# A change to a kernel

A Trainium2 kernel in raw Bass. Each change is traced through the code before it is run; then its result is given, and at the end why.

## The inputs

From the reference program:

~~~python
D_MODEL = 1024
BATCH = 1
SEQ = 512
DEPTH = 1
EPS = 1e-6
A_HEAD_DIM = 64
A_HEADS_PER_GROUP = 4
A_GROUPS = ((128, 1), (512, 4), (2048, 16))
A_HEADS = A_HEADS_PER_GROUP * len(A_GROUPS)
A_WIDTH = A_HEADS * A_HEAD_DIM
A_OUT = A_HEADS_PER_GROUP * A_HEAD_DIM
A_ROT_DIM = A_HEAD_DIM // 4
A_ROPE_THETA = 500000.0
B_HEADS = 8
B_NOPE = 64
B_ROPE = 32
B_QK = B_NOPE + B_ROPE
B_V = 64
B_Q_RANK = 512
B_KV_RANK = 256
B_ROPE_THETA = 10000.0
B_BLOCK = 128
B_OUT = B_HEADS * B_V
D_FF = 4 * D_MODEL
IN_A = 3 * A_WIDTH
IN_B = B_Q_RANK + B_KV_RANK + B_ROPE
IN_G = 2 * D_MODEL
IN_TOTAL = IN_A + IN_B + IN_G
CHUNK = 64
Q_BLOCK = 128
NEG_BIG = -1e30
EXP_CLIP = 60.0
D_MIX = D_MODEL
N_MIXERS = 4
GROUP_W = D_MIX // N_MIXERS
S5_CH = 16
S5_GROUPS = GROUP_W // S5_CH
S5_STATE = 64
S5_DT_MIN = 1e-3
S5_DT_MAX = 1e-1
HG_HEADS = 4
HG_DH = GROUP_W // HG_HEADS
FOX_HEADS = 4
FOX_DH = GROUP_W // FOX_HEADS
ML_HEADS = 4
ML_DH = GROUP_W // ML_HEADS
ML_CONV = 4
F32 = jnp.float32
def setup_inputs(seed=0):
    out = dict(first_inputs(seed))
    for name, value in second_inputs(seed + 1).items():
        if name != "x":
            out[name + "_2"] = value
    return out
def setup_inputs(seed=0):
    import zlib
    import numpy as np
    out = dict(_drawn_inputs(seed))
    spreads = {}
    factors = {'b_gate': 7.981,
     's5_lambda_re_2': 64.0,
     's5_c_re_2': 2.726,
     'mix_gain_2': 5.301,
     'ln_mix_pre_2': 3.481,
     'ln_mix_post_2': 4.694,
     'ln_ffn_pre_2': 4.369,
     'ln_ffn_post_2': 22.994,
     's5_b_re_2': 2.791,
     's5_b_im_2': 2.947,
     's5_c_im_2': 5.696}
    for name, (base, spread) in spreads.items():
        noise = np.random.default_rng([zlib.crc32(name.encode()), seed]).standard_normal(out[name].shape)
        drawn = base * np.exp(spread * noise) if base else spread * noise
        out[name] = jnp.asarray(drawn.astype(out[name].dtype))
    for name, factor in factors.items():
        out[name] = (out[name] * factor).astype(out[name].dtype)
    return out
~~~

## The kernel

This version passes the check below. Parts that the changes do not touch are left out, as marked.

~~~python
from contextlib import ExitStack
import numpy as np
import concourse.bass as bass
from concourse import mybir
ALU = mybir.AluOpType
ACT = mybir.ActivationFunctionType
AX = mybir.AxisListType
F32 = mybir.dt.float32
BF16 = mybir.dt.bfloat16
F32R = mybir.dt.float32r
P = 128
S = 512
T = S // P
D = 1024
KD = D // P
EPS = 1e-6
KB = 1024
DH = 64
# ... lines 19 to 21 left out
B_HEADS = 8
B_QK = 96
# ... lines 24 to 42 left out
    def __init__(self, sem):
        self.sem = sem
        self.base = 0
# ... lines 46 to 48 left out
    def __init__(self, hi, lo):
        self.hi, self.lo = hi, lo
# ... lines 51 to 83 left out
    def sig(name):
        if name not in k.sems:
            k.sems[name] = Signal(ctx.enter_context(nc.semaphore(name)))
        return k.sems[name]
    k.sig = sig
# ... lines 89 to 100 left out
    def __init__(self, src, at=0, per=1, row=0):
        self.src, self.at, self.per, self.row = src, at, per, row
class Weights:
    def __init__(self, pieces, before):
        self.pieces = pieces
        self.n = sum(p.src.shape[1] if p.per == 1 else p.per * p.src.shape[2] for p in pieces)
        self.landed = before + 16 * len(pieces)
def add_weights(k, *pieces):
    g = len(k.chunks)
    before = k.chunks[g - SLOTS].landed if g >= SLOTS else 0
    k.chunks.append(Weights(pieces, before))
def columns_of(d, name, chunks, per, width, a, b, beside=None):
# ... lines 113 to 194 left out
    def __init__(self, eng, signal):
        self.eng, self.s = eng, signal
# ... lines 197 to 201 left out
    def __init__(self, k, at):
        self.k = k
        self.gain = k.sb("op_gain", at[0], [P, D])
        self.xn = k.sb("op_xn", at[1], [P, 2, D])
        self.junk = k.sb("op_junk", at[2], [P, D])
        self.poles_act, self.poles_dve = s5_poles(k)
        self.ms, self.rs, self.half = k.stat[:, 0:2 * T], k.stat[:, 2 * T:3 * T], k.stat[:, 3 * T:3 * T + 1]
        (self.cols_in, self.ident_in, self.spread, self.gained, self.sumsq, self.mean, self.root, self.scaled, self.turned,
         self.high, self.low, self.low_pool) = (k.sig("op_" + n) for n in (
             "cols", "ident", "spread", "gained", "sumsq", "mean", "root", "scaled", "turned", "high", "low", "low_pool"))
    def banks(self, t):
        return [self.k.pb[4 + t % 2 * 2 + c] for c in range(2)]
    def sync(self, sp):
        k, d = self.k, self.k.d
        for t in range(T):
            sp.dma_start(k.h[:, t, :], d["x"][t * P:(t + 1) * P, :]).then_inc(k.x_in[t].sem, 16)
        issue_chunks(k, sp, SLOTS)
        consts = ((k.identb[:, :], "identb"), (k.mask_band[:, :], "mask_band"),
                  (k.mask_d4[:, :], "mask_d4"), (k.mask_d16[:, :], "mask_d16"),
                  (k.mask_row[:, :], "mask_row"), (k.mask_col[:, :], "mask_col"),
                  (k.mask_lev[:, :, :], "mask_lev"), (k.ropeA[:, :, :, :], "ropeA"),
                  (k.ropeB[:, :, :], "ropeB"))
        for dst, name in consts:
            sp.dma_start(dst, d[name]).then_inc(k.c_in.sem, 16)
        sp.wait_ge(k.c_in.sem, 16 * len(consts))
# ... lines 227 to 338 left out
        k.sig(n) for n in ("norm_sumsq", "norm_root", "norm_scaled", "norm_turned", "norm_evac_act", "norm_evac_dve"))
# ... lines 340 to 401 left out
def stage_gemm(k, steps, evac, owner=None, act_each=None, dve_each=None, dve_tail=None, pool=None,
               needs=(), closing=None, opening=None, begun=0, sync=None, ahead=LEAD, pe_tail=None):
    nc = k.nc
    done, free_act, free_dve = (k.sig(n) for n in ("gemm_done", "gemm_free_act", "gemm_free_dve"))
# ... lines 406 to 409 left out
    end = chunks[-1] + 1
# ... lines 411 to 512 left out
    free_act.base, free_dve.base = a, v
# ... lines 514 to 520 left out
    def __init__(self, k, steps, evac, rounds):
        self.k, self.steps, self.evac, self.rounds, self.steps_on_pe = k, steps, evac, rounds, rounds
        self.done, self.free = k.sig("beside_done"), k.sig("beside_free")
        note_freed(k, steps, self.done)
        self.first, self.end = steps[0][0], steps[-1][0] + 1
        self.units = [(i, u) for i in range(len(steps)) for u in range(2)]
# ... lines 527 to 530 left out
    def sync(self, sp):
        issue_chunks(self.k, sp, self.end + SLOTS)
# ... lines 533 to 567 left out
class LatentNorms:
    def __init__(self, k, qc, kvc, kb_junk):
        self.k = k
        self.parts = [(qc[:, :, :], 512, k.stat[:, 0:T], k.stat[:, T:2 * T]),
                      (kvc[:, :, :], 256, k.stat[:, 2 * T:3 * T], k.stat[:, 3 * T:4 * T])]
        self.half = k.stat[:, 4 * T:5 * T]
        self.junk = k.sb("norm_junk", kb_junk, [P, 512])
        self.sq, self.mean, self.root = (k.sig("norm_" + n) for n in ("sumsq", "mean", "root"))
# ... lines 576 to 598 left out
class GatesAndTurns:
    early = True
    def __init__(self, k, steps, evac, turns, order, rounds):
        self.k, self.steps, self.evac, self.turns, self.order, self.rounds = k, steps, evac, turns, order, rounds
        self.steps_on_pe = max(rounds) + 1
        self.done, self.free = k.sig("beside_done"), k.sig("beside_free")
        self.turned, self.high, self.low = (k.sig("norm_" + n) for n in ("turned", "evac_act", "evac_dve"))
        note_freed(k, steps, self.done)
        self.first, self.end = steps[0][0], steps[-1][0] + 1
        self.place = {x: n for n, x in enumerate(order)}
    def bank(self, x):
        return self.k.pb[6 + self.place[x] % 2]
# ... lines 611 to 617 stand in the diff
    def pool(self, pool):
        pass
    def unit(self, pe, kind, n, half):
        k, x = self.k, (kind, n)
# ... lines 622 to 647 left out
    def keep(self, act, r):
        for kind, n, half in self.rounds.get(r, ()):
            if kind == "turn":
                _, f, dst, gain = self.turns[n]
                act.wait_ge(self.turned.sem, self.turned.base + n + 1)
                self.k.nc.scalar.mul(dst.hi[:, f, :], self.bank((kind, n))[:, :], gain).then_inc(self.high.sem, 1)
# ... lines 654 to 656 left out
        for kind, n, half in self.rounds.get(r, ()):
# ... lines 658 to 666 left out
        for kind, n, half in self.rounds.get(r, ()):
            if kind == "gate" and half and (n % 2 or n == 14):
                split(self.k, eng, min(self.steps[n][0] + 1 + LEAD, self.end + LEAD))
    def next_tiles(self, pe, exps):
        pe.wait_ge(*exps)
        pe.wait_ge(self.low.sem, self.low.base + 4)
        wait_chunk(self.k, pe, self.up[0][0])
        for _, _, out, pairs, first, last in self.up:
            products(self.k, out, pairs, first, last).then_inc(self.k.sig("gemm_done").sem, 1)
# ... lines 676 to 680 left out
def stage_attention(k, batches, scale, bufs_kb, sums_kept=False, beside=None, paired=False):
    nc = k.nc
    nb = len(batches)
    scored, negmax, expd, turned, ev_act, ev_dve, mixed, out_free = (
        k.sig(n) for n in ("att_scored", "att_negmax", "att_exp", "att_turned", "att_ptT_act", "att_ptT_dve",
                           "att_mixed", "att_out"))
# ... lines 687 to 689 left out
    ns = max(len(b["segs"]) for b in batches)
    mx = k.sb(f"mx{k.att_n}", bufs_kb + 8, [P, nb, ns])
    nm = k.sb(f"nm{k.att_n}", bufs_kb + 8.5, [P, nb, ns])
# ... lines 693 to 704 stand in the diff
            def scores(i):
                b = batches[i]
                if i >= 2:
                    pe.wait_ge(expd.sem, expd.base + i - 1)
                for (c0, c1), parts in zip(b["segs"], b["scores"]):
                    for m, (a, r, lo, hi, *row) in enumerate(parts):
# ... lines 711 to 714 left out
            def scores_of_pair(i):
                if i:
                    pe.wait_ge(expd.sem, expd.base + i)
# ... lines 718 to 727 left out
            def turn(i):
                b = batches[i]
                pe.wait_ge(expd.sem, expd.base + i + 1)
# ... lines 731 to 736 left out
            def mix(i):
# ... lines 738 to 740 left out
                if i >= 2:
                    pe.wait_ge(out_free.sem, out_free.base + i - 1)
# ... lines 743 to 762 left out
            if paired and beside.early:
                beside.next_tiles(pe, (expd.sem, expd.base + nb))
# ... lines 765 to 785 left out
        def _(act):
            def exponentials(i):
# ... lines 788 to 795 left out
                e.then_inc(expd.sem, 1)
            for i in range(0, nb + 1, 2) if paired and beside.early else ():
                beside.keep(act, i - 2)
                beside.keep(act, i - 1)
                if i < nb:
                    exponentials(i)
# ... lines 802 to 807 stand in the diff
                if i < nb:
# ... lines 809 to 811 left out
                if i < nb:
# ... lines 813 to 827 left out
        def _(dve):
# ... lines 829 to 840 left out
            def normalise(j):
                b = batches[j]
                m = len(b["segs"])
                dve.wait_ge(expd.sem, expd.base + j + 1)
                link(nc.vector.reciprocal(li[:, j, 0:m], ls[:, j, 0:m]))
                dve.wait_ge(mixed.sem, mixed.base + j + 1)
                if m == 1:
                    nc.vector.tensor_scalar(b["out"], k.pb[4 + j % 2][:, 0:DH], li[:, j, 0:1], None,
                                            ALU.mult).then_inc(out_free.sem, 1)
                else:
                    nc.vector.tensor_tensor(
                        b["out"], k.pb[4 + j % 2][:, 0:m * DH].rearrange("p (m e) -> p m e", m=m),
                        li[:, j, 0:m].unsqueeze(2).to_broadcast([P, m, DH]), ALU.mult).then_inc(out_free.sem, 1)
            for i in range(0, nb + 2, 2) if paired else ():
                if beside.early:
                    beside.lows(dve, i - 2)
                    beside.lows(dve, i - 1)
                if i < nb:
                    maximum(i)
                    maximum(i + 1)
# ... lines 861 to 866 stand in the diff
                        beside.dve(dve, i + 1)
# ... lines 868 to 870 left out
                if i < nb:
# ... lines 872 to 891 left out
def latent_scores(k, qT, kT, n):
    t, h = n // 2 % T, 2 * (n // (2 * T)) + n % 2
    k.nc.tensor.matmul(k.pb[4 + n % 4][:, :], qT[0:B_QK, h, t * P:(t + 1) * P], kT[0:B_QK, h, :],
                       start=True, stop=True).then_inc(k.sig("att_scored").sem, 1)
def stage_latent_attention(k, qT, kT, v, oT, sync, after):
    nc = k.nc
    nb, steps, scale = T * B_HEADS, T * B_HEADS // 2, B_QK ** -0.5
    probs = k.sb("mla_probs", 185, [P, 4, S])
    probsT = k.sb("mla_probsT", 195, [P, 4, S])
    mx, nm, ls, li = (k.sb("mla_" + n, 193 + i / 4, [P, nb]) for i, n in enumerate(("max", "negmax", "sum", "inverse")))
    scored, negmax, expd, scaled, turned, copied, mixed, high, low = (
# ... lines 903 to 905 left out
    with nc.Block() as block:
# ... lines 907 to 910 left out
        def _(pe):
# ... lines 912 to 917 stand in the diff
                if n >= 2:
# ... lines 919 to 923 left out
            def mix(s):
# ... lines 925 to 947 left out
                products(k, out, pairs, True, True).then_inc(k.sig("gemm_done").sem, 1)
        @block.scalar
        def _(act):
            def exponential(n):
# ... lines 952 to 954 left out
                nc.scalar.activation(probs[:, n % 4, :], SCORES[n % 4][:, :], ACT.Exp, bias=nm[:, n:n + 1], scale=scale,
                                     accum_out=ls[:, n:n + 1]).then_inc(expd.sem, 1)
# ... lines 957 to 1017 left out
def stage_turn(k, items, before=None, sync=None, norms=None, gates=None, begun=0, pe_tail=None):
# ... lines 1019 to 1083 left out
    ev_act.base, ev_dve.base = a, v
# ... lines 1085 to 1094 left out
    def __init__(self, k, tag, g, lhs, phases, gain_name, at, pre=None, part=None, needs=None, out=None, aside=None,
                 ahead=None, lead=None):
        self.k, self.first, self.lhs, self.phases, self.pre = k, g, lhs, phases, pre
        self.end = g + 2 * len(phases)
        self.lead = lead
        self.part, self.needs, self.out, self.aside = part, needs or {}, out, aside
        self.ahead, self.ahead_done = ahead or ((), None)
# ... lines 1102 to 1129 left out
    def sync(self, sp, after=None):
# ... lines 1131 to 1327 left out
        def add(t):
            dve.wait_ge(self.root.sem, self.root.base + per * t + 1)
            for c in range(2):
                h = k.h[:, t, self.cols(c)]
                dve.wait_ge(self.scaled.sem, self.scaled.base + 2 * t + c + 1)
                v.scalar_tensor_tensor(out=h, in0=self.z[:, self.cols(c)], scalar=self.rs[:, t:t + 1], in1=h,
                                       op0=ALU.mult, op1=ALU.add).then_inc(self.added.sem, 1)
# ... lines 1335 to 1413 left out
def gemm(k, g, kt, per, tiles, j, banks=range(8)):
    steps = []
    for k0 in range(0, kt, per):
        k1 = min(k0 + per, kt)
        for n, (m, cols, lhs, rhs, (c0, width, row)) in enumerate(tiles):
            pairs = []
            for f in range(k0, k1):
                w = slot(k, g, (f - k0) * row + c0, (f - k0) * row + c0 + width)
                pairs.append((lhs(f) if lhs else w, rhs(f) if rhs else w))
            steps.append((g, j + n, k.pb[banks[(j + n) % len(banks)]][0:m, 0:cols], pairs, k0 == 0, k1 == kt))
        g += 1
    return steps, j + len(tiles), g
# ... lines 1426 to 1431 left out
def first_block(k):
# ... lines 1433 to 1438 left out
    kpe = k.sb("kpe", 152, [P, T, 32])
    kpT = k.sb("kpT", 185, [32, S])
    gates = k.sb("gates", 152.5, [P, 16, S])
    steps, dst, j = [], [], 0
# ... lines 1443 to 1459 left out
    stage_gemm(k, steps, evac_a, opening=opening, act_each=opening.poles("act"), dve_each=opening.poles("dve"), ahead=1)
# ... lines 1461 to 1465 left out
    items = [([qk[:, g_, t, f * P:(f + 1) * P] for t in range(T)], P, qk[:, g_, :, f * P:(f + 1) * P], None, T if g_ else 0)
# ... lines 1467 to 1474 left out
    steps, j = [], 0
# ... lines 1476 to 1485 left out
    rounds = {0: (2,), 2: (3, 4), 4: (5,), 6: (6, 7), 8: (8,)}
    rounds = {r: [("gate", n, half) for n in ns for half in range(2)] for r, ns in rounds.items()}
    rounds.update({10 + 2 * n: [("gate", 9 + n, 0), ("gate", 9 + n, 1)] + ([("turn", n, 0)] if n < 6 else [])
                   for n in range(7)})
    beside = GatesAndTurns(k, steps, evac_gates, turns, order, rounds)
    norms = LatentNorms(k, qc, kvc, 195)
    stage_turn(k, items, rope_a, sync=beside.sync_begun, norms=norms, gates=beside)
    norms.close()
    oA = k.sb("oA", 195, [P, 3, T, 260])
    batches = []
    for grp, pair, t in [(grp, pair, None) for grp in (1, 2) for pair in range(2)] + [
            (0, pair, t) for pair in range(2) for t in range(T)]:
        for h in (2 * pair, 2 * pair + 1):
# ... lines 1499 to 1508 left out
            else:
# ... lines 1510 to 1512 left out
                batches.append(dict(
                    segs=[(0, w)],
                    scores=[[(q[:, t, :], kk[:, a:b, :], 0, w),
                             (k.identb[:, :], k.mask_band[:, m0:m0 + w], 0, w)]],
# ... lines 1517 to 1526 stand in the diff
        s, j, g = gemm(k, g, 4, 4, uq, j)
        steps += s
    s, j, g = gemm(k, g, 2, 2, token_tiles(lambda perm, f, t: kvcT[:, f, t * P:(t + 1) * P],
# ... lines 1530 to 1533 left out
    def evac_b(who, eng, j, ps):
        t, half = j % 4, (j // 4) % 2
        if j < 8:
            return scaled(who, qB[:, t, half * 4:half * 4 + 4, :].rearrange("p h e -> p (h e)"), ps, norms.root_of(0, t))
# ... lines 1538 to 1544 stand in the diff
    def turn_outputs(pe, release):
        pe.wait_ge(mix.ready.sem, mix.ready.base + 5)
        for f, (srcs, *_) in enumerate(items[0:2]):
# ... lines 1548 to 1554 stand in the diff
    k.gain_rows = k.d["scratch"][0].rearrange("s n -> (s n)")[0:3 * D].rearrange("(i n) -> i n", i=3)
    def keep_rows(sp):
        sp.dma_start(k.gain_rows.rearrange("i (f e) -> (i f) e", e=P), rows[:, 0:P]).then_inc(k.rows_kept.sem, 16)
        sp.wait_ge(k.rows_kept.sem, 16)
    qTb = k.sb("qTb", 104, [P, 8, S])
    kTb = k.sb("kTb", 120, [P, 8, S])
    items.append(([k.cols[:, pre:pre + 24]] * T, 24, rows[:, :], None))
# ... lines 1562 to 1568 stand in the diff
    mixT = k.split("mixT", 16, [P, KD, S], 32)
    ga, gb = k.sb("gated_a", 185, [P, KD, S]), k.sb("gated_b", 104, [P, 2, S])
    steps, j = [], 0
    s, j, g = gemm(k, g, 2, 2, feature_tiles(mixAT, range(0, D, P), D), j)
# ... lines 1573 to 1577 left out
    free, summed, high, ended = k.sig("gemm_free_dve"), k.sig("gated_sum"), k.sig("gated_high"), k.sig("gated_low")
# ... lines 1579 to 1589 left out
    def add(pool):
        for f in range(KD):
            pool.wait_ge(free.sem, free.base + KD + f + 1)
            nc.gpsimd.tensor_tensor(ga[:, f, :], ga[:, f, :], gb[:, f % 2, :], ALU.add).then_inc(summed.sem, 1)
    def split_sum(act, j):
        if j < 2 * KD:
            nc.scalar.activation(gates[:, j, :], gates[:, j, :], ACT.Sigmoid).then_inc(gate_made.sem, 1)
# ... lines 1597 to 1600 left out
    def last_low(dve):
        low(dve, KD - 2)
        low(dve, KD - 1).then_inc(ended.sem, 1)
    k.s5_in = S5Inputs(k)
    begun, _, _ = gemm(k, g + 4, KD, 8, feature_tiles(k.xT, (0, P), 2 * P), 0)
    closing = Closing(k, "mix1", g, lambda f, t: mixT[:, f, t * P:(t + 1) * P], FULL_DEPTH, "norm_mix_post",
                      (108, 112, 116, 128, 120), pre=0, aside=k.s5_in, ahead=(begun, k.sig("gemm_done")),
                      needs={(0, 0): (free.sem, free.base + KD + 6), (1, 0): (ended.sem, ended.base + 1)})
    stage_gemm(k, steps, gated, lambda j: "dve", act_each=split_sum, dve_tail=last_low, pool=add, closing=closing,
               begun=len(after[0:3]))
# ... lines 1611 to 1620 left out
    steps, j, needs, tile = [], 0, {}, []
    for part in range(MLP1_PARTS):
# ... lines 1623 to 1631 left out
        tile += [("up", part, f) for f in range(H)]
# ... lines 1633 to 1641 left out
    up = [i for i, x in enumerate(tile) if x[0] == "up"]
    taken = k.sig("gemm_free_dve").base
    begun2, _, _ = gemm(k, g + 4, KD, 8, feature_tiles(k.xT, (0, P), 2 * P), 0, range(4))
    closing = Closing(k, "mlp1", g, lambda f, t: hid[:, f, t * P:(t + 1) * P], FULL_DEPTH, "norm_mlp_post",
                      (152, 120, 124, 156, 104), pre=1, part=y, ahead=(begun2, k.sig("proj2_done")),
                      needs={(0, 0): (k.sig("gemm_free_dve").sem, taken + up[-5] + 1),
                             (1, 0): (k.sig("gemm_free_dve").sem, taken + up[-1] + 1)})
    def evac_ff(who, eng, j, ps):
        kind, part, f = tile[j]
# ... lines 1651 to 1662 left out
    stage_gemm(k, steps, evac_ff, lambda j: "both" if tile[j][0] == "up" else "dve", needs=needs,
               pool=s5_powers(k, er, ei, 166), closing=closing, begun=len(begun))
    k.g = closing.end
    k.s5_powers = er, ei
# ... lines 1667 to 1675 stand in the diff
        self.oc, self.t2 = k.sb("oc", 185, [P, T, 256]), k.sb("combtmp", 189, [P, T, 256])
        self.w3, self.mxw, self.sumw = (k.sb("w3", 193, [P, 3, T, 4]), k.sb("mxw", 193.25, [P, T, 4]),
                                        k.sb("sumw", 193.5, [P, T, 4]))
# ... lines 1679 to 1702 stand in the diff
            v.tensor_tensor(oA[:, 0, :, 256 + 2 * pair:258 + 2 * pair], a, b, ALU.subtract).then_inc(self.ready.sem, 1)
    def rope_key(self, dve):
        link, kpe = Chain(dve, self.k.sig("dve_chain")), self.kpe
        cos, sin = self.k.ropeB[:, :, 0:16], self.k.ropeB[:, :, 16:32]
        link(rotate(self.k, dve, kpe[:, :, 0:16], kpe[:, :, 16:32], cos, sin, [self.tmpk[:, i] for i in range(4)]))
        link(self.k.nc.vector.tensor_copy(self.kB[:, :, :, DH:96], kpe[:, :, :].unsqueeze(2).to_broadcast([P, T, 8, 32])))
    def weights(self, dve):
        v = self.k.nc.vector
        link = Chain(dve, self.k.sig("dve_chain"))
        dve.wait_ge(self.back.sem, 32)
        ls = [s[:, :, 256:260] for s in self.sources()]
        link(v.tensor_tensor(self.mxw[:, :, :], ls[0], ls[1], ALU.max))
        link(v.tensor_tensor(self.mxw[:, :, :], self.mxw[:, :, :], ls[2], ALU.max))
        for i in range(3):
            v.tensor_tensor(self.w3[:, i], ls[i], self.mxw[:, :, :], ALU.subtract).then_inc(self.done.sem, 1)
# ... lines 1718 to 1728 left out
    def add(self, dve, i):
        v, oc, t2 = self.k.nc.vector, self.oc, self.t2
        link = Chain(dve, self.k.sig("dve_chain"))
        dst = (oc if i == 0 else t2)[:, :, :].rearrange("p t (h e) -> p t h e", h=4)
        link(v.tensor_tensor(dst, self.sources()[i][:, :, 0:256].rearrange("p t (h e) -> p t h e", h=4),
                             self.w3[:, i].unsqueeze(3).to_broadcast([P, T, 4, DH]), ALU.mult))
        if i == 1:
            link(v.tensor_tensor(oc[:, :, :], oc[:, :, :], t2[:, :, :], ALU.add))
        elif i == 2:
            v.tensor_tensor(oc[:, :, :], oc[:, :, :], t2[:, :, :], ALU.add).then_inc(self.ready.sem, 1)
            dve.wait_ge(self.ready.sem, self.ready.base + 5)
    def rope_query(self, dve):
        k, qB = self.k, self.qB
        dve.wait_ge(self.evac_act.sem, self.evac_base + 4)
        cos, sin = k.ropeB[:, :, 0:16], k.ropeB[:, :, 16:32]
        Chain(dve, k.sig("dve_chain"))(rotate(
# ... lines 1745 to 1773 stand in the diff
    fm = k.sb("fm", 104, [P, 14, S])
# ... lines 1775 to 1787 left out
    end = stage_recurrent(k, side)
    begun, _, _ = gemm(k, g + 4, KD, 8, feature_tiles(k.xT, (0, P), 2 * P), 0)
    closing = Closing(k, "mix2", g, end.operand, FULL_DEPTH, "ln_mix_post_2", (176, 142, 150, 180, 196), pre=2, lead=end,
                      ahead=(begun, k.sig("gemm_done")))
# ... lines 1792 to 1796 left out
    steps, j, needs, tile, n = [], 0, {}, [], 0
    for part, tiles in enumerate(FF2_PARTS):
# ... lines 1799 to 1816 left out
    def evac_glu(who, eng, j, ps):
        kind, n, f = tile[j]
# ... lines 1819 to 1832 left out
        if j < len(tile) and tile[j][0] == "up":
# ... lines 1834 to 1836 left out
        if j and tile[j - 1][0] == "up":
# ... lines 1838 to 1896 left out
    def __init__(self, k):
        self.k = k
        self.br, self.bi = k.sb("s5_b_re", 166, [P, 8, 32]), k.sb("s5_b_im", 167, [P, 8, 32])
        self.bb = k.sb("s5_bb", 168, [P, 2, 8, 32])
        self.bt = k.sb("s5_bt", 170, [P, 2, 8, 32])
        self.bT = k.sb("s5_bT", 160, [P, 2, 2, P])
        self.cT = k.sb("s5_cT", 162, [P, 3, 8, 32])
        self.p_in, self.scaled, self.turned = (k.sig(n) for n in ("s5_in", "s5_scaled", "s5_turned"))
# ... lines 1905 to 1968 left out
def stage_proj2(k, g):
# ... lines 1970 to 1979 left out
    done, copied = k.sig("proj2_done"), k.sig("proj2_copied")
    steps, j, first = [], 0, g
# ... lines 1982 to 1992 left out
    n_tiles, end = j, g
# ... lines 1994 to 1999 left out
    gates = k.hg_gates
# ... lines 2001 to 2021 left out
    with nc.Block() as block:
# ... lines 2023 to 2028 left out
        def _(pe):
            def inject(*units):
                if units[0] == 0:
                    pe.wait_ge(copied.sem, copied.base + 2)
                else:
                    pe.wait_ge(taken.sem, taken.base + units[0])
                for c in range(2):
                    for n in units:
                        q = 32 * (n % 4)
                        mm = nc.tensor.matmul(BU[n][c][:, :], bT[q:q + 32, c, n // 4, :], uT[q:q + 32, n // 4, :],
                                              start=True, stop=True, tile_position=(q, 0))
                        if c == 1:
                            mm.then_inc(bu.sem, 1)
# ... lines 2042 to 2052 left out
            for i, (c, j, out, pairs, start, last) in enumerate(steps):
                if i < 2:
# ... lines 2055 to 2060 stand in the diff
                    project(4, 5)
                if c not in seen:
                    seen.add(c)
                    n = c - first - 2
                    if n == 3:
# ... lines 2066 to 2072 stand in the diff
                    wait_chunk(k, pe, c)
                if start and held[j] is not None:
                    pe.wait_ge(copied.sem, copied.base + held[j] + 1)
                elif start and j >= j_tm:
# ... lines 2077 to 2084 left out
        def _(act):
            split_hi(k, act, first + LEAD)
            for j in range(n_tiles):
# ... lines 2088 to 2099 left out
                if j == n_tiles - 3:
                    act.wait_ge(prod.sem, prod.base + 7)
                    gates.parts(act)
                if j == n_tiles - 2:
# ... lines 2104 to 2110 stand in the diff
            link = Chain(dve, k.sig("dve_chain"))
            def unit(n):
# ... lines 2113 to 2146 left out
                                   op0=ALU.mult, op1=ALU.add)
# ... lines 2148 to 2154 stand in the diff
                    link(v.scalar_tensor_tensor(out=cv[:, f, i:], in0=x[:, 0:S - i],
# ... lines 2156 to 2182 left out
class GateRows:
    def __init__(self, k):
# ... lines 2185 to 2194 left out
        self.parts = [k.sb(f"rows_split{i}", kb, [P, 2, S], F32R) for i, kb in enumerate((156, 112, 108))]
        self.moved, self.ones, self.split = k.sig("rows_moved"), k.sig("rows_ones"), k.sig("rows_parts")
        self.low, self.log, self.made, self.turned = (k.sig("rows_" + n) for n in ("low", "log", "made", "turned"))
    def sync(self, sp):
        k = self.k
        sp.wait_ge(self.split.sem, self.split.base + 3)
        sp.wait_ge(self.ones.sem, self.ones.base + 3)
        for dst, row, i in ((k.f_left, 0, 0), (k.f_right, 2, 1), (k.m_row, 0, 2)):
            for p in range(2):
                sp.dma_start(plain(dst[row + p::32, :]), plain(self.parts[i][0:4, p, :])).then_inc(self.moved.sem, 16)
# ... lines 2205 to 2210 left out
    def logs(self, act):
        k, e = self.k, self.e
        act.wait_ge(self.low.sem, self.low.base + 1)
        k.nc.scalar.activation(e[0:4, :, :], e[0:4, :, :], ACT.Exp).then_inc(self.log.sem, 1)
        act.wait_ge(self.log.sem, self.log.base + 1)
        k.nc.scalar.activation(e[0:4, :, :], e[0:4, :, :], ACT.Ln, bias=1.0).then_inc(self.log.sem, 1)
    def small(self, dve):
        k, v, e, m = self.k, self.k.nc.vector, self.e[0:4, :, :], self.mn[0:4, :, :]
        link = Chain(dve, k.sig("dve_chain"))
        z = k.grow[0:4, 0::2, :]
        v.memset(self.zero[0:4, :], 0.0)
        v.tensor_scalar(m, z, 0.0, None, ALU.min)
        v.scalar_tensor_tensor(out=e, in0=z, scalar=-1.0, in1=z, op0=ALU.mult, op1=ALU.min).then_inc(self.low.sem, 1)
# ... lines 2224 to 2241 left out
        for part, (row, sign) in zip(self.parts, self.sources()):
# ... lines 2243 to 2246 left out
        for part, (row, sign) in zip(self.parts, self.sources()):
# ... lines 2248 to 2274 left out
class HgrnGates:
# ... lines 2276 to 2279 left out
        self.part, self.X = (k.sb("hg_gate_" + n, at, [P, 4, 256])[:, :, :] for n, at in (("part", 172), ("x", 124)))
# ... lines 2281 to 2287 left out
        self.low, self.log, self.neg, self.exp, self.weighed, self.log2, self.sigm, self.ready = (
            k.sig("hg_gate_" + n) for n in ("low", "log", "neg", "exp", "weighed", "log2", "sigmoid", "ready"))
# ... lines 2290 to 2293 left out
    def negative(self, dve):
        dve.wait_ge(self.low.sem, self.low.base + 1)
        self.k.nc.vector.tensor_scalar(self.X, self.z, -1.0, 60.0, ALU.mult, ALU.min).then_inc(self.neg.sem, 1)
    def bound_ends(self, dve):
        k, v, lbt = self.k, self.k.nc.vector, self.lbt
        link = Chain(dve, k.sig("dve_chain"))
        dve.wait_ge(self.lb_exp.sem, self.lb_exp.base + 1)
        link(v.reciprocal(lbt[:, 1, :], lbt[:, 0, :]))
        link(v.tensor_tensor(lbt[:, 1, :], lbt[:, 1, :], lbt[:, 0, :], ALU.mult))
        link(v.tensor_tensor(lbt[:, 2, :], lbt[:, 1, :], lbt[:, 1, :], ALU.subtract))
        link(v.tensor_scalar(lbt[:, 2, :], lbt[:, 2, :], 0.0, None, ALU.max))
        v.tensor_scalar(lbt[:, 3, :], lbt[:, 2, :], -1.0, 1.0, ALU.mult, ALU.add).then_inc(self.lb.sem, 1)
    def pool(self, pool, converted, root_of_squares):
        k, g, z, X, kk = self.k, self.k.nc.gpsimd, self.z, self.X, self.kk
# ... lines 2308 to 2310 left out
        pool.wait_ge(self.log.sem, self.log.base + 4)
        g.tensor_tensor(self.part, self.part, X, ALU.add).then_inc(self.low.sem, 1)
# ... lines 2313 to 2325 left out
        x.then_inc(self.ready.sem, 1)
        root_of_squares(pool)
    def parts(self, act):
        self.k.nc.scalar.activation(self.part, self.z, ACT.Relu, scale=-1.0).then_inc(self.log.sem, 1)
    def magnitudes(self, act):
        a = self.k.nc.scalar
# ... lines 2332 to 2341 stand in the diff
        act.wait_ge(self.neg.sem, self.neg.base + 1)
        self.k.nc.scalar.activation(self.X, self.X, ACT.Exp).then_inc(self.exp.sem, 1)
    def logs2(self, act):
        act.wait_ge(self.weighed.sem, self.weighed.base + 1)
        self.k.nc.scalar.activation(self.X, self.X, ACT.Ln, bias=1.0).then_inc(self.log2.sem, 1)
    def sigmoid(self, act):
        self.k.nc.scalar.activation(self.kk[:, :, :], self.k.fm[:, 4:6, :], ACT.Sigmoid,
                                    scale=-1.0).then_inc(self.sigm.sem, 1)
    def sums(self, dve):
        dve.wait_ge(self.ready.sem, self.ready.base + 1)
# ... lines 2352 to 2359 left out
class FoxSide:
    early = False
    def __init__(self, k, g):
# ... lines 2363 to 2377 left out
        self.done, self.free = k.sig("side_done"), k.sig("side_free")
        self.given, self.cubed, self.sigmoid, self.gelu, self.high, self.low, self.gated = (
            k.sig("s5_" + n) for n in ("y", "cubed", "sigmoid", "gelu", "gelu_high", "gelu_low", "gated"))
        self.summed, self.conv_sigmoid = k.sig("conv_summed"), k.sig("conv_sigmoid")
        self.hg = k.hg_gates
        self.order = (("tm", 0), ("tm", 1), ("glu", 0), ("glu", 1), ("tm", 2), ("tm", 3), ("gm", 0), ("gm", 1))
        self.at = {x: n for n, x in enumerate(self.order)}
        self.rounds = {1: (("tm", 0, 0, 2), ("tm", 0, 1, 2)), 2: (("tm", 1, 0, 2),), 3: (("tm", 1, 1, 2),),
                       4: (("glu", 0, 0, 2), ("glu", 0, 1, 2)), 5: (("glu", 1, 0, 2), ("glu", 1, 1, 2)),
                       6: (("tm", 2, 0, 2),), 7: (("tm", 2, 1, 2),), 8: (("tm", 3, 0, 2), ("tm", 3, 1, 2)),
                       9: (("gm", 0, 0, 4),), 10: (("stat", 0, 0, 1), ("gm", 0, 1, 4)), 11: (("gm", 0, 2, 4),),
                       12: (("spread", 0, 0, 1), ("gm", 0, 3, 4)), 14: (("gm", 1, 0, 4), ("gm", 1, 1, 4)),
                       15: (("gm", 1, 2, 4),), 16: (("gm", 1, 3, 4),)}
# ... lines 2391 to 2394 left out
    def sync(self, sp):
        issue_chunks(self.k, sp, self.g + 3 + SLOTS)
# ... lines 2397 to 2410 left out
    def pe(self, pe, r):
        k, g = self.k, self.g
        for kind, i, part, parts in self.rounds.get(r, ()):
# ... lines 2414 to 2444 left out
            else:
                wait_chunk(k, pe, g if kind == "tm" else g + 2)
                w = KD // parts
                mm = products(k, self.bank(n)[:, 0:256] if kind == "tm" else self.bank(n)[:, :],
                              self.pairs[kind, i][w * part:w * part + w], part == 0, part == parts - 1)
            if part == parts - 1:
                mm.then_inc(self.done.sem, 1)
    def act(self, act, r):
# ... lines 2453 to 2459 stand in the diff
            ps = self.bank(n)
            act.wait_ge(self.done.sem, self.done.base + n + 1)
            if kind == "tm":
                x = a.copy(k.tm[:, 0, i, :], ps[:, 0:256])
            elif kind == "glu":
# ... lines 2465 to 2468 left out
        if r == 1:
            act.wait_ge(self.cubed.sem, self.cubed.base + 1)
            a.activation(self.t1[:, :, :], self.t1[:, :, :], ACT.Sigmoid,
                         scale=2.0 * float(np.sqrt(2.0 / np.pi))).then_inc(self.sigmoid.sem, 1)
        elif r == 2:
            act.wait_ge(self.gelu.sem, self.gelu.base + 1)
# ... lines 2475 to 2485 stand in the diff
            act.wait_ge(self.gated.sem, self.gated.base + 1)
# ... lines 2487 to 2489 left out
        elif r == 11:
# ... lines 2491 to 2494 left out
    def dve(self, dve, r):
# ... lines 2496 to 2505 left out
        elif r == 2:
            dve.wait_ge(self.sigmoid.sem, self.sigmoid.base + 1)
            v.tensor_tensor(self.gT[:, :, :], yS[:, :, :], t1[:, :, :], ALU.mult).then_inc(self.gelu.sem, 1)
        elif r == 3:
# ... lines 2510 to 2524 stand in the diff
                link(v.scalar_tensor_tensor(out=cv[:, f, i:], in0=x[:, 0:S - i],
# ... lines 2526 to 2557 left out
def stage_fox(k, g):
    batches = []
# ... lines 2560 to 2572 left out
    stage_attention(k, batches, 1.0, 158, beside=side, paired=True)
# ... lines 2574 to 2578 left out
    hg = side.hg
    b, kk = hg.b, hg.kk
    end = MixerEnd(k, acc_of=116)
    X = k.sb("hg_x", 32, [P, 2, 2, S])
# ... lines 2583 to 2595 left out
    nl, steps = len(halves), 2 * T
# ... lines 2597 to 2738 left out
            def logs(n):
                h, u = step_of(n)
                c0 = u * P
                if n:
                    pe.wait_ge(dec.sem, dec.base + n)
                nc.tensor.matmul(LOGS[:, c0:S], k.f_right[32 * h:32 * h + 2, 0:P], k.m_row[32 * h:32 * h + 2, c0:S],
                                 start=True, stop=False, tile_position=(32 * h, 0), skip_group_check=True)
                nc.tensor.matmul(LOGS[:, c0:c0 + P], k.identb[:, :], k.mask_col[:, :], start=False,
                                 stop=True, skip_group_check=True).then_inc(dm.sem, 1)
# ... lines 2748 to 3047 left out
    parts = {"mix_pre": columns(x["norm_mix_pre"]), "b_gate": columns(x["b_gate"]),
             "q_norm": columns(x["mla_q_norm"]), "kv_norm": columns(x["mla_kv_norm"]),
             "mlp_pre": columns(x["norm_mlp_pre"]), "mix_pre2": lb("ln_mix_pre_2"),
             "ffn_pre2": lb("ln_ffn_pre_2"), "mix_gain2": lb("mix_gain_2"),
             "hg_lb": lb("hgrn_lb_logits_2"),
             "conv_w": np.ascontiguousarray(x["mlstm_conv_w_2"][0].reshape(4, 4, P).transpose(2, 1, 0).reshape(P, 16)),
# ... lines 3054 to 3109 left out
~~~

## The check

Each version is built for the chip and then run in the instruction-level simulator with its race detector on. The run must end, and the outputs must be finite and agree with the reference within bounds. A version can fail by a data race, a semaphore race, a deadlock, NaN or inf, wrong values, a read of memory that it has not written, or a refusal by the build. The simulator fills memory that was never written with NaN and refuses most reads of bytes that still belong to an earlier tile.

## Change 1, to the kernel above

~~~diff
--- before.py
+++ after.py
@@ -611,7 +611,13 @@
     def released(self, x):
         kind, n = x
         return (self.free.sem, self.free.base + n + 1) if kind == "gate" else (self.low.sem, self.low.base + n + 1)
-    def sync(self, sp):
+    def sync(self, sp, normalised):
+        issue_chunks(self.k, sp, self.end)
+        sp.wait_ge(*normalised)
+        self.combine.send(sp)
+        issue_chunks(self.k, sp, self.end + 2)
+        sp.wait_ge(self.done.sem, self.done.base + len(self.steps))
+        self.combine.fetch(sp)
         issue_chunks(self.k, sp, self.end + SLOTS)
     def sync_begun(self, sp):
         issue_chunks(self.k, sp, self.first + 1 + SLOTS)
@@ -693,12 +699,17 @@
     ls = k.sb(f"ls{k.att_n}", bufs_kb + 9, [P, nb, ns])
     li = k.sb(f"li{k.att_n}", bufs_kb + 9.5, [P, nb, ns])
     chain = k.sig("dve_chain")
+    combine = beside.combine if beside is not None and beside.early else None
+    if combine is not None:
+        combine.mx, combine.nm, combine.ls = mx, nm, ls
     def width(b):
         return b["segs"][-1][1]
     with nc.Block() as block:
         @block.sync
         def _(sp):
-            if beside is not None:
+            if beside is not None and beside.early:
+                beside.sync(sp, (out_free.sem, out_free.base + 8))
+            elif beside is not None:
                 beside.sync(sp)
         @block.tensor
         def _(pe):
@@ -802,6 +813,12 @@
                     exponentials(i + 1)
                 beside.splits(split_hi, act, i - 2)
                 beside.splits(split_hi, act, i - 1)
+                if i == 12:
+                    act.wait_ge(expd.sem, expd.base + 8)
+                    combine.logs(act, 0, 8)
+                elif i == nb - 2:
+                    act.wait_ge(expd.sem, expd.base + nb)
+                    combine.logs(act, 8, nb)
                 if i < nb:
                     evac("act", act, i)
             for i in range(0, nb + 1, 2) if paired and not beside.early else ():
@@ -861,6 +878,10 @@
                 if beside.early:
                     beside.splits(split_lo, dve, i - 2)
                     beside.splits(split_lo, dve, i - 1)
+                    if i == 14:
+                        combine.group_sums(dve)
+                    elif i == nb:
+                        combine.pair_sums(dve)
                 else:
                     beside.dve(dve, i)
                     if i < nb:
@@ -912,6 +933,7 @@
             def scores(n):
                 if n >= 4:
                     pe.wait_ge(expd.sem, expd.base + n - 3)
+                if n:
                     latent_scores(k, qT, kT, n)
             def turn(n):
                 pe.wait_ge(scaled.sem, scaled.base + n + 1)
@@ -1517,10 +1539,11 @@
                     values=[[v[:, grp, u, h * DH:(h + 1) * DH] for u in range(a, b)]],
                     out=oA[:, grp, t, h * DH:(h + 1) * DH]))
     uq = token_tiles(lambda perm, f, t: qcT[:, f, t * P:(t + 1) * P], [(0, 384, 0)], 384)
-    beside.up = gemm(k, g, 4, 4, uq, 0)[0][0:2]
-    shares = stage_attention(k, batches, DH ** -0.5, 185, True, beside, paired=True)
+    beside.up = gemm(k, g, 4, 4, uq, 0)[0][0:1]
     qB = k.sb("qB", 24.25, [P, T, 8, 96])
     kB = k.sb("kB", 140, [P, T, 8, 96])
+    mix = beside.combine = Combine(k, oA, qB, kB, kpe)
+    stage_attention(k, batches, DH ** -0.5, 185, True, beside, paired=True)
     vB = k.sb("vB", 36.25, [P, T, 8, DH])
     steps, dst, j = [], [], 0
     for _ in range(2):
@@ -1538,7 +1561,6 @@
         kv = ps.rearrange("p (h e) -> p h e", h=4)
         scaled(who, kB[:, t, half * 4:half * 4 + 4, 0:DH], kv[:, :, 0:DH], norms.root_of(1, t))
         return scaled(who, vB[:, t, half * 4:half * 4 + 4, :], kv[:, :, DH:], norms.root_of(1, t))
-    mix = Combine(k, oA, shares, qB, kB, kpe)
     mixAT = k.split("mixAT", 16, [P, 2, S], 20)
     pre = COLS["mlp_pre"][0]
     items = [([mix.oc[:, t, f * P:(f + 1) * P] for t in range(T)], P, mixAT[:, f, :], None) for f in range(2)]
@@ -1548,7 +1570,7 @@
             pe.wait_ge(*release[8 + f])
             turn_tokens(k, f, srcs, P).then_inc(k.sig("turn_done").sem, 1)
     stage_gemm(k, steps, evac_b, lambda j: "dve" if j % 2 and j < 8 else "act", act_each=mix.act, dve_each=mix.dve,
-               sync=mix.sync, ahead=1, begun=2, pe_tail=turn_outputs)
+               ahead=1, begun=1, pe_tail=turn_outputs)
     mix.close()
     rows = k.sb("pre_gains", 44.25, [24, S])
     k.rows_kept = k.sig("rows_kept")
@@ -1562,7 +1584,7 @@
     for h in range(B_HEADS):
         items.append(([qB[:, t, h, :] for t in range(T)], 96, qTb[0:96, h, :], None))
         items.append(([kB[:, t, h, :] for t in range(T)], 96, kTb[0:96, h, :], None))
-    stage_turn(k, items, begun=2, pe_tail=lambda pe: [latent_scores(k, qTb, kTb, n) for n in range(4)])
+    stage_turn(k, items, begun=2, pe_tail=lambda pe: latent_scores(k, qTb, kTb, 0))
     oBT = k.split("oBT", 136, [P, 4, S], 144)
     after, _, _ = gemm(k, g, 2, 2, feature_tiles(mixAT, range(0, D, P), D), 0)
     stage_latent_attention(k, qTb, kTb, vB, oBT, keep_rows, after[0:3])
@@ -1667,9 +1689,8 @@
     return None
 W_OA = 260
 class Combine:
-    def __init__(self, k, oA, shares, qB, kB, kpe):
+    def __init__(self, k, oA, qB, kB, kpe):
         self.k, self.oA, self.qB, self.kB, self.kpe = k, oA, qB, kB, kpe
-        self.mx, self.nm, self.ls = shares
         self.logged, self.ready = k.sig("act_chain"), k.sig("combine_ready")
         self.sent, self.back, self.done, self.exp = (k.sig("combine_" + n) for n in ("sent", "back", "done", "exp"))
         self.nat = k.sb("natA", 16, [P, 2, T, W_OA])
@@ -1679,24 +1700,29 @@
         self.tmpq, self.tmpk = k.sb("ropetmpq", 195, [P, 4, T, 8, 16]), k.sb("ropetmpk", 46.5, [P, 4, T, 16])
         self.evac_act = k.sig("gemm_free_act")
         self.evac_base = self.evac_act.base
-    def sync(self, sp):
+    def send(self, sp):
         d, oA = self.k.d, self.oA
-        sp.wait_ge(self.ready.sem, self.ready.base + 4)
+        sp.wait_ge(self.ready.sem, self.ready.base + 2)
         for t in range(T):
             for i in range(2):
                 sp.dma_start(d["scratch"][i, t::T, :], oA[:, 1 + i, t, :]).then_inc(self.sent.sem, 16)
+    def fetch(self, sp):
         sp.wait_ge(self.sent.sem, 16 * 2 * T)
         for i in range(2):
-            sp.dma_start(self.nat[:, i, :, :], d["scratch"][i].rearrange("(t p) n -> p t n", p=P)).then_inc(self.back.sem, 16)
-    def logs(self, act):
-        self.k.nc.scalar.activation(self.mx[:, :, :], self.ls[:, :, :], ACT.Ln).then_inc(self.logged.sem, 1)
-    def log_sums(self, dve):
+            sp.dma_start(self.nat[:, i, :, :],
+                         self.k.d["scratch"][i].rearrange("(t p) n -> p t n", p=P)).then_inc(self.back.sem, 16)
+    def logs(self, act, a, b):
+        self.k.nc.scalar.activation(self.mx[:, a:b, :], self.ls[:, a:b, :], ACT.Ln).then_inc(self.logged.sem, 1)
+    def group_sums(self, dve):
         v, oA = self.k.nc.vector, self.oA
         dve.wait_ge(self.logged.sem, self.logged.base + 1)
         for grp in (1, 2):
             at = slice(4 * grp - 4, 4 * grp)
             v.tensor_tensor(oA[:, grp, :, 256:260].rearrange("p t h -> p h t"), self.mx[:, at, :], self.nm[:, at, :],
                             ALU.subtract).then_inc(self.ready.sem, 1)
+    def pair_sums(self, dve):
+        v, oA = self.k.nc.vector, self.oA
+        dve.wait_ge(self.logged.sem, self.logged.base + 2)
         for pair in range(2):
             at = slice(8 + 8 * pair, 16 + 8 * pair)
             a, b = (x[:, at, 0].rearrange("p (t h) -> p t h", h=2) for x in (self.mx, self.nm))
@@ -1745,29 +1771,25 @@
             k, dve, qB[:, :, :, 64:80], qB[:, :, :, 80:96], cos.unsqueeze(2).to_broadcast([P, T, 8, 16]),
             sin.unsqueeze(2).to_broadcast([P, T, 8, 16]), [self.tmpq[:, i] for i in range(4)]))
     def act(self, act, j):
-        if j == 0:
-            self.logs(act)
-        if j == 6:
+        if j == 4:
             act.wait_ge(self.done.sem, self.done.base + 3)
             self.k.nc.scalar.activation(self.w3[:, :, :, :], self.w3[:, :, :, :], ACT.Exp).then_inc(self.exp.sem, 1)
     def dve(self, dve, j):
         if j == 0:
-            self.log_sums(dve)
-        elif j == 1:
             self.rope_key(dve)
-        elif j == 5:
+        elif j == 2:
             self.weights(dve)
-        elif j == 6:
+        elif j == 4:
             self.sums(dve)
             self.add(dve, 0)
-        elif j in (7, 8):
-            self.add(dve, j - 6)
-        elif j == 10:
+        elif j in (5, 6):
+            self.add(dve, j - 4)
+        elif j == 8:
             self.rope_query(dve)
     def close(self):
         self.done.base += 3
         self.exp.base += 1
-        self.logged.base += 1
+        self.logged.base += 2
         self.ready.base += 5
 def second_block(k, out):
     nc, g = k.nc, k.g
@@ -2055,6 +2077,8 @@
                     continue
                 if i == 10:
                     rows.read(pe)
+                if i == 12:
+                    inject(4, 5)
                 if i in (10, 14):
                     project(i // 2 - 5, i // 2 - 4)
                 if i == j_tm + 6:
@@ -2066,7 +2090,7 @@
                         rows.turn(pe)
                     if n == 8:
                         project(6)
-                    if n in (0, 2, 4):
+                    if n in (0, 2):
                         inject(n, n + 1)
                     if n in (6, 7):
                         inject(n)
@@ -2104,7 +2128,7 @@
                     act.wait_ge(summed.sem, summed.base + 2)
                     gates.magnitudes(act)
             split_hi(k, act, end + LEAD)
-            gates.logs(act)
+            gates.small(act)
         @block.vector
         def _(dve):
             v = nc.vector
@@ -2148,7 +2172,7 @@
             dve.wait_ge(prod.sem, prod.base + 5)
             dve.wait_ge(copied.sem, copied.base + PROJ2_TILES.index(13) + 1)
             cv = k.conv
-            for f in range(3):
+            for f in range(2):
                 x = fm[:, 10 + f, :]
                 link(v.tensor_scalar(cv[:, f, :], x, col(k, "conv_w", 4 * f + 3), None, ALU.mult))
                 for i in (1, 2):
@@ -2332,10 +2356,11 @@
         a.activation(self.X, self.z, ACT.Abs).then_inc(self.log.sem, 1)
         act.wait_ge(self.lb_in.sem, self.lb_in.base + 1)
         a.activation(self.lbt[:, 0, :], self.lbt[:, 0, :], ACT.Exp).then_inc(self.lb_exp.sem, 1)
+    def small(self, act):
+        act.wait_ge(self.log.sem, self.log.base + 2)
+        self.k.nc.scalar.activation(self.X, self.X, ACT.Exp, scale=-1.0).then_inc(self.log.sem, 1)
     def logs(self, act):
         a = self.k.nc.scalar
-        act.wait_ge(self.log.sem, self.log.base + 2)
-        a.activation(self.X, self.X, ACT.Exp, scale=-1.0).then_inc(self.log.sem, 1)
         act.wait_ge(self.log.sem, self.log.base + 3)
         a.activation(self.X, self.X, ACT.Ln, bias=1.0).then_inc(self.log.sem, 1)
     def exponential(self, act):
@@ -2453,7 +2478,9 @@
         k, a = self.k, self.k.nc.scalar
         if r == 0:
             split_hi(k, act, self.g + 2)
-        for kind, i, part, parts in self.rounds.get(r - 1, ()):
+            self.hg.logs(act)
+        ended = self.rounds.get(r - 1, ()) + self.rounds.get(r, ()) if r % 2 else ()
+        for kind, i, part, parts in ended:
             if part < parts - 1 or kind in ("stat", "spread"):
                 continue
             n = self.at[(kind, i)]
@@ -2475,11 +2502,12 @@
             a.copy(self.gs.hi[:, :, :], self.gT[:, :, :]).then_inc(self.high.sem, 1)
         elif r == 4:
             split_hi(k, act, self.g + 3)
+        elif r == 5:
+            self.hg.sigmoid(act)
+        elif r == 6:
             self.hg.exponential(act)
-        elif r == 6:
-            self.hg.sigmoid(act)
+        elif r == 8:
             self.hg.logs2(act)
-        elif r == 8:
             act.wait_ge(self.gated.sem, self.gated.base + 1)
             a.activation(self.sq[:, :, :], self.sg[:, :, :], ACT.Square).then_inc(self.squared.sem, 1)
         elif r == 10:
@@ -2510,15 +2538,16 @@
             dve.wait_ge(self.high.sem, self.high.base + 1)
             v.tensor_tensor(self.gs.lo[:, :, :], self.gT[:, :, :], plain(self.gs.hi[:, :, :]),
                             ALU.subtract).then_inc(self.low.sem, 1)
-            self.hg.bound_ends(dve)
-            self.hg.negative(dve)
         elif r == 5:
             split_lo(k, dve, self.g + 3)
         elif r == 7:
             dve.wait_ge(self.free.sem, self.free.base + self.at[("glu", 1)] + 1)
             v.tensor_tensor(self.sg[:, :, :], self.sg[:, :, :], self.gT[:, :, :], ALU.mult).then_inc(self.gated.sem, 1)
-        elif r == 4:
-            f = 3
+        if r == 4:
+            self.hg.bound_ends(dve)
+            self.hg.negative(dve)
+        elif r in (6, 8):
+            f = r // 2 - 1
             x = k.fm[:, 10 + f, :]
             link(v.tensor_scalar(cv[:, f, :], x, col(k, "conv_w", 4 * f + 3), None, ALU.mult))
             for i in (1, 2):
~~~

### Trace

1. Hunks in order.
- `GatesAndTurns.sync` sends and fetches the combine data between chunk issues.
- `stage_attention` hands `mx`, `nm`, `ls` to `combine` and passes `out_free.base + 8`.
- ACT runs `logs` at i=12 and i=nb-2. DVE runs `group_sums` at 14 and `pair_sums` at nb.
- Latent `scores` issues for every n except 0; the tail before it issues only n=0.
- `beside.up` drops to one tile with `begun=1`. `Combine` is built before attention and is split into `send`/`fetch`.
- The hooks of `Combine` move to j = 0, 2, 4, 5, 6, 8. `logged.base` grows by 2.
- In proj2, `inject(4, 5)` moves to i=12, `small` replaces `logs`, and the convolution covers f=0,1.
- In `FoxSide`, evacuation is grouped on odd rounds, the gate steps move, and the convolution does f=2,3 at r=6,8.

2. Is `send` ordered after all of its source bytes? It reads `oA[:, 1 + i, t, :]`, 260 columns of groups 1 and 2. Two groups times two pairs times two heads give batches 0 to 7. `out_free.base + 8` covers columns 0:256 and `ready.base + 2` covers 256:260 of both groups. Both sources are ordered.

3. Do the trips occur? nb = 8 + 2*4*2 = 24. ACT's `range(0, 25, 2)` contains 12 and 22. DVE's `range(0, 26, 2)` contains 14 and 24. At i=12 ACT has issued exponentials 0 to 13 and waits for 8; at 22 it has issued 24 and waits for 24. `logs(0,8)` makes logged 1 and `logs(8,24)` makes it 2. DVE waits for 1, then 2. At i=12 the log precedes `evac` on ACT, and at i=22 likewise, so DVE's wait depends on nothing later. These printed lines form no cycle.

4. May ACT overwrite `mx`? DVE reads it to form the negative maximum, and the exponentials use the result. The expd wait makes that use finished for 0..7 and later for 8..23. `nm` is complete for the same reason. `w3` at 193 KiB aliases `mx`, but `weights` is in the next block, after `pair_sums`. Whether another user of `act_chain` runs in attention is in left-out lines. The printed writes are ordered.

5. Can `fetch` overwrite live bytes? `natA` takes 2*4*260*4 = 8320 bytes from 16 KiB and ends just short of 24.25, where `qB` starts. SP waits for `done.base + len(steps)`, so every gate product has finished, and for 128 = 16*2*4 on `sent`. `weights` waits for `back` 32, the full count of two DMAs, as the Trainium skill's DMA page requires for landed data. The chunk arithmetic around `end + 2` depends on SLOTS and LEAD, which are left out.

6. Counts: `ready` receives 2 + 2 in attention and 1 from `add(2)`, so `turn_outputs` at base+5 and `close` at 5 agree. One tile is started ahead and `begun=1`. `evac_base` is now captured before attention; the printed beside work uses `beside_free`, and no printed attention line moves `gemm_free_act.base`.

7. Latent scores: n=0 goes to bank 4 in the tail, then n=1,2,3 to banks 5, 6, 7 after the block boundary. n=4 returns to bank 4 behind `expd.base + 1`. This closes with the `n >= 4` wait.

8. `Combine.dve` in the query GEMM: which engine writes `qB`? The evacuation choice is `"dve" if j % 2 and j < 8 else "act"`, so ACT writes j=0,2,4,6 and DVE writes j=1,3,5,7. Tile 7 has t=3, half=1 and writes `qB[:, 3, 4:8, :]`, columns 64:96 included.

9. What orders DVE's tile 7 before `rope_query`? That method waits for `evac_act` base+4, which counts only ACT's four tiles. It then starts `rotate`, which reads `qB[:, :, :, 64:80]`. The Chain wraps the result of `rotate` and so acts after it. Formerly `add(2)` ran at j=8, after tile 7, and ended with `dve.wait_ge(self.ready.sem, self.ready.base + 5)`. That is a wait on a later DVE instruction than tile 7. `rope_query` at j=10 was therefore behind it.

10. With the change, `add(2)` runs at j=6 and its links and wait finish before tile 7 is evacuated. At j=8 `rope_query` follows with no printed self-wait in between. Does DVE order close it? The Trainium skill's VectorE page says the DRAIN does not make a same-engine read after write safe. The next tile's `gemm_done` comes from PE and says nothing of DVE's tile 7. A further wait could stand in the left-out DVE loop of `stage_gemm`; no printed line gives one. The read of `qB` is unordered with tile 7's write.

11. Does the tail of `rotate` rescue it? Its scratch `tmpq` at 195 overlaps `oA[:, 0]`, whose reads in `add(0)` are linked, so that part is clean. The first products still read `qB` directly, so the suspicion of step 10 stays.

12. HGRN gate counts: `parts` 1, absolute value 2, `small` waits 2 and makes 3, `logs` at r=0 waits 3 and makes 4, and the pool waits 4. `bound_ends`/`negative` at DVE r=4 precede `exponential` at ACT r=6, then `logs2` at r=8. The counts agree.

13. Fox evacuation: r=1 takes `tm0`, r=3 takes `tm1`, r=5 takes `glu0` and `glu1`, r=7 takes `tm2`, r=9 takes `tm3`. DVE r=7 needs `glu1` freed, given at r=5. Convolution f = 6//2-1 = 2 and 8//2-1 = 3 complete the 0,1 of proj2. The exact interleaving of `act` with PE is left out. `inject(4, 5)` at i=12 still waits for `taken.base + 4`; its bank neighbours are also left out.

14. Weighing: the combine transfers close on full counts. The fault that stands on the printed lines is the DVE evacuation of query tile 7 against `rope_query` on the same engine, whose only intervening self-wait moved ahead of the write. It would be met as an unordered write and read of `qB`. The residual doubt is a wait in the hidden GEMM loop. The forecast is a data race.

Verdict before the run: it fails with a data race (chance of passing: 38 in 100).

### Result

The version failed with a data race.

~~~text
RaceCondition: Single-core race (core 0)
READ(qB_1330) without proper synchronization with prior op WRITE(qB_1330) which is DVE instruction #251, but this READ is only synchronized with DVE instructions through #250.
Prior Instruction I-2909 : DVE TensorScalarPtr wait:S[gemm_done]>=33 out=[dt.float32@qB_1330_set+2688:[[3072, 128], [1, 384]]] in=[dt.float32@bank7_set:[[512, 128], [1, 384]], dt.float32@stat_69_set+7:[[64, 128], [1, 1]]] op0=AluOpType.mult reverse0=False op1=AluOpType.bypass reverse1=False apply_transpose=False is_tensor_scalar_addr=False is_scalar_tensor_tensor=False is_tensor_tensor_scan=False negate_second_output=False  update:S[gemm_free_dve]++1
Current Instruction I-2911 : DVE TensorTensor wait:S[gemm_free_act]>=17 out=[dt.float32@ropetmpq_1338_set:[[2048, 128], [1, 512]]] in=[dt.float32@qB_1330_set+64:[[3072, 128], [96, 32], [1, 16]], dt.float32@ropeB_67_set:[[128, 128], [32, 4], [0, 8], [1, 16]]] op=AluOpType.mult 
~~~

## Trying a fix

Steps 9 and 10 found it: the write at `qB` offset 2688 = 3*768 + 4*96 is tile 7, DVE #251. The read at +64 waits only for `gemm_free_act` 17. `rope_query` must also wait for the four DVE evacuations counted by `gemm_free_dve`.

~~~diff
--- before.py
+++ after.py
@@ -1701,4 +1701,6 @@
         self.evac_act = k.sig("gemm_free_act")
         self.evac_base = self.evac_act.base
+        self.evac_dve = k.sig("gemm_free_dve")
+        self.evac_dve_base = self.evac_dve.base
     def send(self, sp):
         d, oA = self.k.d, self.oA
@@ -1767,4 +1769,5 @@
         k, qB = self.k, self.qB
         dve.wait_ge(self.evac_act.sem, self.evac_base + 4)
+        dve.wait_ge(self.evac_dve.sem, self.evac_dve_base + 4)
         cos, sin = k.ropeB[:, :, 0:16], k.ropeB[:, :, 16:32]
         Chain(dve, k.sig("dve_chain"))(rotate(
~~~

DVE evacuates tiles 1, 3, 5 and 7 with one increment each, so base + 4 includes tile 7, issued before the read; the wait cannot block on later work. The base is taken beside that of ACT and likely stays unchanged through attention. The main doubt is a later fault hidden so far, likely in the regrouped `FoxSide` rounds, whose convolution now ends twice and whose increments are left out. Chance of passing: 70 in 100.

The patched version passed the check.

The run confirms that the wait on `gemm_free_dve` cures the race, and it met no further fault; the patched version was not run on a chip. The wait ends at tile 7's increment, so it adds no order beyond the fault. That `gemm_free_dve` keeps its base through attention rests on left-out lines; the pass shows that the wait reaches tile 7. The forecast's doubt about the `FoxSide` convolution guessed at left-out increments; the pass does not bear it out, though no run tested that hunk alone.

## Why change 1 failed

The rule that decides the case: the DRAIN after every DVE op does not make a same-engine read after write safe, as the VectorE page of the Trainium skill says, so a wait or an explicit drain is needed. Before the change the self-wait that ends `add(2)`, at j=8, stood between tile 7 and `rope_query`. Harm on a chip is unclear: the page measured stale scalar operands and stale tails, while this read reaches tile 7's columns only in its last 64 of 512 elements.

The trace in hindsight. Steps 8 to 10 decided it. Step 11 is incomplete: `tmpq` takes 8192 bytes while `oA[:, 0]` takes 4160, so it also reaches `oA[:, 1]`, whose outgoing DMAs `fetch` waits for. Step 10 left open a wait in the hidden GEMM loop; the result shows that none covers tile 7. Step 14 calls the self-wait of `add(2)` the only intervening one. That is too strong: the `link` of `add(2)`, which orders its write of `t2` before the next line's read, also ran at j=8 after tile 7 and moved with it. Steps 4, 5, 6 and 13 leaned on left-out lines for `act_chain`, chunk limits, `gemm_free_act` and the bank neighbours; the patched version keeps all of these and passed the check.

To carry over. When hooks move earlier in an evacuation loop shared by ACT and DVE, list which tiles each engine writes before the consumer, and check that a DVE consumer still stands behind an explicit drain or waits, directly or through another engine, on the increment of a DVE compute instruction at or after the last DVE tile that it reads, since a wait inside a moved neighbour may have been the only cover.
